# A change to a kernel

A Trainium2 kernel in raw Bass. Each change is traced through the code before it is run; then its result is given, and at the end why.

## The inputs

From the reference program:

~~~python
D_MODEL = 1024
BATCH = 1
SEQ = 128
DEPTH = 2
DEC_BATCH = 1
DEC_SEQ = 512
PAST_LEN = 128
GRID_W = 64
POOL_WINDOWS = (2, 4, 8, 16)
POOL_GROUPS = 4
POOL_GC = 128
POOL_WIDTH = POOL_GROUPS * POOL_GC
NA_HEADS = 8
NA_HEAD_DIM = 64
NA_WIDTH = NA_HEADS * NA_HEAD_DIM
NA_WIN_ROWS = 8
NA_WIN_COLS = 16
MLA_HEADS = 8
MLA_NOPE_DIM = 64
MLA_ROPE_DIM = 32
MLA_V_DIM = 64
MLA_QK_DIM = MLA_NOPE_DIM + MLA_ROPE_DIM
MLA_Q_LORA = 384
MLA_KV_LORA = 256
MLA_WIDTH = MLA_HEADS * MLA_V_DIM
N_BRANCHES = 3
BRANCH_WIDTH = 512
IN_SPLIT_SIZES = (POOL_WIDTH, NA_WIDTH, NA_WIDTH, NA_WIDTH, MLA_Q_LORA, MLA_KV_LORA, MLA_ROPE_DIM, N_BRANCHES * D_MODEL)
IN_COLS = POOL_WIDTH + 3 * NA_WIDTH + MLA_Q_LORA + MLA_KV_LORA + MLA_ROPE_DIM + N_BRANCHES * D_MODEL
N_GROUPS = 4
EXPERTS_PER_GROUP = 4
N_EXPERTS = N_GROUPS * EXPERTS_PER_GROUP
TOP_K = 2
EXPERT_FF = 256
ROPE_BASE = 10000.0
EPS = 1e-6
Q_BLOCK = 128
NEG_INF = -1e30
kernel_name = 'hybrid_diffusion_prefix_step'
~~~

The reference program's inputs, by name, type and shape:

~~~text
x_prompt: float32 [1, 128, 1024]
x_sample: float32 [1, 512, 1024]
cache_na_k: float32 [1, 2, 128, 8, 64]
cache_na_v: float32 [1, 2, 128, 8, 64]
cache_mla_ckv: float32 [1, 2, 128, 256]
cache_mla_kpe: float32 [1, 2, 128, 32]
c: float32 [1, 1024]
c_ctx: float32 [1024]
w_mod: float32 [2, 1024, 6144]
b_mod: float32 [2, 6144]
g_pre_mix: float32 [2, 1024]
g_post_mix: float32 [2, 1024]
g_pre_ffn: float32 [2, 1024]
g_post_ffn: float32 [2, 1024]
w_in: float32 [2, 1024, 5792]
w_pool: float32 [2, 4, 128, 128]
pool_scale: float32 [2, 512]
na_rpb: float32 [2, 8, 15, 31]
mla_q_norm: float32 [2, 384]
mla_w_uq: float32 [2, 384, 768]
mla_kv_norm: float32 [2, 256]
mla_w_ukv: float32 [2, 256, 1024]
w_branch: float32 [2, 3, 512, 1024]
w_out: float32 [2, 1024, 1024]
w_group_router: float32 [2, 1024, 4]
w_expert_router: float32 [2, 1024, 16]
w_exp_gate: float32 [2, 16, 1024, 256]
w_exp_up: float32 [2, 16, 1024, 256]
w_exp_down: float32 [2, 16, 256, 1024]
~~~

## The kernel

This version passes the check below. Parts that the changes do not touch are left out, as marked.

~~~python
import concourse.bass as bass
from concourse import mybir
from contextlib import ExitStack
F32 = mybir.dt.float32
U32 = mybir.dt.uint32
ALU = mybir.AluOpType
ACT = mybir.ActivationFunctionType
AX_X = mybir.AxisListType.X
ds = bass.ds
P = 128
D = 1024
KD = D // P
N_CTX, N_LAT = 128, 512
T = N_CTX + N_LAT
TT = T // P
N_CACHE = 128
KEYS = T + N_CACHE
KT = KEYS // P
DEPTH = 2
GW = 64
ROWS = N_LAT // GW
WIN = 16
NH, HD = 8, 64
NM = NH * HD // P
RD = 32
QKD = HD + RD
QL, KVL = 384, 256
QT, KVT = QL // P, KVL // P
LOW = QL + KVL + RD
MOD = 6 * D
NMOD = MOD // 512
EPS = 1e-6
NG, EG = 4, 4
NE = NG * EG
FF = 256
FT = FF // P
DR = 14
POOL_W = (2, 4, 8, 16)
PADT = 8 + N_CTX + 16 + N_LAT + 8
C_AT, L_AT = 8, 8 + N_CTX + 16
BLOCK = P
NB = (2 * T + NE * (BLOCK - 1)) // BLOCK
NB += NB % 2
NEG = -1e30
LEAST = -3e38
U_AT, NQ_AT, NK_AT, NV_AT, LOW_AT, G_AT = 0, 512, 1024, 1536, 2048, 2048 + LOW
NPAIR = 3
NSLOT = 3
SLOT = 4096
LAG_PT, LAG_PV = 2, 3
def attention_steps():
    return [(h, t) for h in range(NH) for t in range(TT)]
MERGE = [(m, n) for c in range(2) for n in range(3) for m in range(4 * c, 4 * c + 4)]
CONST_COLS = [("ident", P), ("tri", P), ("ones", P), ("mask", GW), ("rope", N_LAT), ("cos", 4 * RD), ("sin", 4 * RD),
              ("rev", TT * EG), ("tok", TT), ("blk", NB), ("edge", 4 * 16)]
MODS = [(j, 0) for j in range(4, NMOD)] + [(j, 1) for j in range(4)]
N_IN = 6
MOD_AT = {("na", 1, 0): 0, ("na", 3, 0): 1, ("na", 5, 0): 2, ("na", 7, 0): 3, ("ml", 1, 0): 4, ("ml", 3, 0): 5}
TAIL = [("y", 0), ("y", 1), ("ht", 0), ("y", 2), ("lg", 0), ("ht", 1), ("y", 3), ("lg", 1), ("ht", 2), ("y", 4),
        ("lg", 2), ("ht", 3), ("mod", 6), ("lg", 3), ("ht", 4), ("mod", 7), ("lg", 4), ("mod", 8), ("mod", 9),
        ("cnt", 0), ("mod", 10), ("mod", 11)]
def mod_before(n):
    return n - 1 if n < N_IN else n - 2 if n >= N_IN + 2 else None
# ... lines 64 to 72 left out
    def attention(kind):
        units = attention_steps()
        for i in range(len(units) + LAG_PV):
            if i < len(units):
                jobs.append((kind + "s", i))
                if (kind, *units[i]) in MOD_AT:
                    jobs.append(("mod", MOD_AT[(kind, *units[i])]))
            if 0 <= i - LAG_PT < len(units):
                jobs.append((kind + "t", i - LAG_PT))
# ... lines 82 to 88 left out
def plan_chunks():
    def mods(a, b):
        return [(("mod", n), ("mod", n)) for n in range(a, b)]
    chunks = [(("nk",), ("nk", NM - 1)), (("nv",), ("nv", TT - 1)), (("nq",), ("nq", NM - 1)), (("u",), ("u", NM - 1))]
    chunks += [(("low", 0), ("low", TT - 1)), (("low", 1), ("low", TT - 1))]
    chunks += mods(0, 4) + [(("ukv",), ("kn", NH - 1)), (("uq",), ("qm", NH - 1))] + mods(4, N_IN)
    for c in range(2):
        for n in range(3):
            chunks += [(("gate", c, n), ("gate", 4 * c + 3, n)), (("branch", c, n), ("branch", 4 * c + 3, n))]
    chunks += [(("out", 0), ("y", TT - 1)), (("out", 1), ("y", TT - 1))] + mods(N_IN, NMOD)
    return chunks
def bass_hybrid_step(nc, x0, k_cache_t, v_cache, ckv_cache_t, kpe_cache_t, c_t, mod_aux, w_mod, w_in, w_pool,
# ... lines 101 to 104 left out
    PAIR_OF = {key: i % NPAIR for i, key in enumerate(jobs)}
    USE_OF = {key: i // NPAIR + 1 for i, key in enumerate(jobs)}
    SLOT_OF = {key: i % NSLOT for i, (key, _) in enumerate(chunks)}
    FILL_OF = {key: i // NSLOT + 1 for i, (key, _) in enumerate(chunks)}
    with ExitStack() as ctx:
        sems = []
        def sem(name):
            s = ctx.enter_context(nc.semaphore(name))
            sems.append(s)
            return s
        def sb(name, shape, dt=F32):
            return ctx.enter_context(nc.sbuf_tensor(name, shape, dt))
        ring = sb("ring", [P, NSLOT * SLOT])
        hT = sb("hT", [P, KD * T])
        ysT = sb("ysT", [P, 2 * NM * T])
        NQ_W, T_W, NK_W, NV_W = NM * T, NH * DR * GW, NM * KEYS, KT * 512
        R1_W = NQ_W + T_W + NK_W + NV_W
        r1 = sb("r1", [P, R1_W])
# ... lines 123 to 133 left out
        def view(buf, at, n, **kw):
            v = buf[:, at:at + n]
            if kw:
                (name, size), = kw.items()
                v = v.rearrange(f"p ({name} z) -> p {name} z", **{name: size})
            return v
        xt = view(ysT, 0, TT * D, t=TT)
        bc1 = [view(u_sb, 0, 2 * D, a=2),
               view(r1, NQ_W + T_W + NK_W, 2 * D, a=2)]
# ... lines 143 to 173 left out
        assert NH * T + NH * KEYS + KT * 512 + 1024 <= R1_W and tail + 512 <= R1_W
        aux_na, aux_ml = view(ysT, NM * T + 2 * PADT, 1024), view(r1, R1_W - 1024, 1024)
        st_in = view(low_tm, T, 512)
        aux = [aux_na] * 4 + [aux_ml] * 2 + [view(low_tm, 0, 1024), view(low_t, 2 * D, 1024)] * 3
        modst = [st_in] * N_IN + [view(r1, tail, 512), view(pp, 2 * D, 512)] * 3
        w13 = [view(ring, (1 - s) * 6144, 4096) for s in range(2)]
        w2s = [view(ring, (1 - s) * 6144 + 4096, 2048) for s in range(2)]
        pro_w = [view(ring, i * SLOT, SLOT, k=KD) for i in range(3)] + [view(r1, 0, SLOT, k=KD)]
        pro_aux = view(r1, SLOT, 4 * 1024, a=4)
        pro_st = view(r1, 2 * SLOT, 4 * 512, a=4)
        xg = view(r1, 0, 2 * D, a=2)
        xgT = view(r1, 2 * D, 2 * D, a=2)
        yo = view(r1, 4 * D, 2 * D, a=2)
        sil = view(r1, 6 * D, 2 * FF, a=2)
        hid = view(r1, 6 * D + 2 * FF, 2 * FF, a=2)
        gb2 = view(u_sb, 0, 2 * D, a=2)
        picks = view(ysT, 0, 4 * D, a=4)
        assert 6 * D + 4 * FF <= (KD + NM + 4) * T
        at = 0
        where = {}
        for name, n in CONST_COLS:
            where[name] = (at, at + n)
            at += n
        def const(name):
            a, b = where[name]
            return cst[:, a:b]
# ... lines 200 to 204 left out
        def sm(n):
            a = sm_at[0]
            sm_at[0] += n
            assert sm_at[0] <= 1000
            return small[:, a:a + n]
        ss, rs, rstd = sm(8), sm(8), sm(8)
# ... lines 211 to 216 left out
        LG = NG + NE
        lg = sm(TT * LG).rearrange("p (t n) -> p t n", t=TT)
        def smt(n):
            return sm(TT * n).rearrange("p (t n) -> p t n", t=TT)
# ... lines 221 to 237 left out
        pair = [ctx.enter_context(nc.psum_tensor(f"pair{i}", [P, 1024], F32)) for i in range(NPAIR)]
        opair = ctx.enter_context(nc.psum_tensor("opair", [P, 1024], F32))
        MID = 512 - T // 2
        KMID = 512 - KEYS // 2
        LMID = 512 - LOW // 2
        mod_rows = nc.dram_tensor("mod_rows", [2, MOD], F32).ap()
        h2_rows = nc.dram_tensor("h2_rows", [T, D], F32).ap()
        slot_token = nc.dram_tensor("slot_token", [NB * BLOCK, 1], U32).ap()
        expert_out = nc.dram_tensor("expert_out", [NB * BLOCK, D], F32).ap()
        consts_in, x_copied, ids_zeroed, list_zeroed, rows_zeroed, cv_in, cv_ready = (
            ctx.enter_context(nc.semaphore(n)) for n in ("consts_in", "x_copied", "ids_zeroed", "list_zeroed", "rows_zeroed", "cv_in", "cv_ready"))
        pro_in = [ctx.enter_context(nc.semaphore(f"pro_in{i}")) for i in range(4)]
        pro_aux_in, pro_filled, pro_step, pro_rows, pro_stored = (
            ctx.enter_context(nc.semaphore(n)) for n in ("pro_aux_in", "pro_filled", "pro_step", "pro_rows", "pro_stored"))
        layer_done = ctx.enter_context(nc.semaphore("layer_done"))
        go = {e: ctx.enter_context(nc.semaphore("go_" + e)) for e in ("pe", "act", "dve", "pool")}
# ... lines 254 to 257 left out
        mod_row, bc_in, x_in = sem("mod_row"), sem("bc_in"), [sem(f"x_in{i}") for i in range(TT)]
        mod_stored = [sem(f"mod_stored{i}") for i in range(2)]
        bias_in, bias_masked, caches_in, small_in, kpe_in = (sem(n) for n in ("bias_in", "bias_masked", "caches_in", "small_in", "kpe_in"))
        pooled, pool_step, kpe_copied = (sem(n) for n in ("pooled", "pool_step", "kpe_copied"))
        dve_step, act_step = sem("dve_step"), sem("act_step")
        ms_ready, root_ready = sem("ms_ready"), sem("root_ready")
        sq_ready, h_ready = sem("sq_ready"), sem("h_ready")
        low_sq, low_ms, low_root, low_scaled = sem("low_sq"), sem("low_ms"), sem("low_root"), sem("low_scaled")
        caches_out, kpe_out = sem("caches_out"), sem("kpe_out")
        q_ready = sem("q_ready")
        biased, exped, scaled, pv_done, o_freed = (sem(n) for n in ("biased", "exped", "scaled", "pv_done", "o_freed"))
        merged, x2_in, gb_in, bc2_in = sem("merged"), sem("x2_in"), sem("gb_in"), sem("bc2_in")
        x2_new, h2_ready, h2_stored = sem("x2_new"), sem("h2_ready"), sem("h2_stored")
        routed_a, routed_b, chosen, slots_ready, list_in, blocks_ready = (
            sem(n) for n in ("routed_a", "routed_b", "chosen", "slots_ready", "list_in", "blocks_ready"))
        scattered, id_ready, ran_on = sem("scattered"), sem("id_ready"), sem("ran_on")
        xg_in = [sem(f"xg_in{i}") for i in range(2)]
        picked = [sem(f"picked{i}") for i in range(2)]
        up_in = [sem(f"up_in{i}") for i in range(2)]
        down_in = [sem(f"down_in{i}") for i in range(2)]
        t_filled, t_freed, h_filled, sil_ready, hid_ready, y_filled, y_read = (
            sem(n) for n in ("t_filled", "t_freed", "h_filled", "sil_ready", "hid_ready", "y_filled", "y_read"))
        yo_stored = [sem(f"yo_stored{i}") for i in range(2)]
        mixed, x_stored, sq3, ms3, root3 = (sem(n) for n in ("mixed", "x_stored", "sq3", "ms3", "root3"))
        def pair_for(eng, key):
            if USE_OF[key] > 1:
                eng.wait_ge(freed[PAIR_OF[key]], USE_OF[key] - 1)
            return pair[PAIR_OF[key]]
        def await_job(eng, key):
            eng.wait_ge(filled[PAIR_OF[key]], USE_OF[key])
            return pair[PAIR_OF[key]]
        def await_read(eng, key):
            eng.wait_ge(freed[PAIR_OF[key]], USE_OF[key])
        def await_mod_stored(eng, n):
            eng.wait_ge(mod_stored[n % 2], 16 * (n // 2 + 1))
        block = ctx.enter_context(nc.Block())
        @block.sync
        def _(sp):
# ... lines 296 to 301 left out
            sp.wait_ge(pro_rows, 4)
            sp.dma_start(mod_rows[:, 0:4 * 512].rearrange("r (b n) -> r b n", b=4), pro_st[0:2]).then_inc(pro_stored, 16)
            with sp.Fori(0, DEPTH) as L:
                def src(key):
# ... lines 306 to 321 left out
                    if kind == "gate":
                        c0 = G_AT + key[2] * D + key[1] * 512
                        return wl[:, :, c0:c0 + 512]
                    if kind == "branch":
                        w = w_branch[ds(L, 1)].rearrange("a n (k p) d -> p (a n k) d", p=P)
# ... lines 327 to 330 left out
                def store_mods(upto):
                    while stored[0] <= upto:
                        n = stored[0]
                        j = MODS[n][0]
                        sp.wait_ge(mod_row, n + 1)
                        sp.dma_start(mod_rows[:, j * 512:(j + 1) * 512], modst[n][0:2]).then_inc(mod_stored[n % 2], 16)
                        stored[0] += 1
                h2_out = h2_rows.rearrange("(t p) d -> p t d", p=P)
                for i, (key, _) in enumerate(chunks):
                    if i >= NSLOT:
                        before, last_reader = chunks[i - NSLOT]
                        await_job(sp, last_reader)
                        if before[0] == "mod":
                            store_mods(before[1])
                    if key[0] == "mod":
                        n = key[1]
                        j, ahead = MODS[n]
                        if mod_before(n) is not None:
                            store_mods(mod_before(n))
                        if n == 4:
# ... lines 351 to 390 left out
                    sp.sem_inc(go[e], 1)
        @block.scalar
        def _(act):
            act.wait_ge(cv_in, 16)
            nc.scalar.activation(cols[:, 0:2 * KD], cvraw, ACT.Silu).then_inc(cv_ready, 1)
            act.wait_ge(x_copied, 16)
            act.wait_ge(pro_stored, 16)
            with act.Fori(0, DEPTH) as L:
                def layer(t):
                    return t[ds(L, 1)]
                steps = [0]
                def chain(ins):
                    ins.then_inc(act_step, 1)
                    steps[0] += 1
                    act.wait_ge(act_step, steps[0])
                for t in range(TT):
                    act.dma_start(xt[:, t, :], x_res[t * P:(t + 1) * P, :]).then_inc(x_in[t], 16)
                for g in range(2):
                    for i, c0 in enumerate((D, 0)):
                        act.dma_start(bc1[g][:, i, :], mod_rows[g:g + 1, c0:c0 + D].partition_broadcast(P)).then_inc(bc_in, 16)
                act.dma_start(cols[:, 2 * KD:2 * KD + NM], layer(pool_scale).rearrange("a p n -> p (a n)")).then_inc(small_in, 16)
                act.dma_start(lown[:, 0:QT], layer(q_norm).rearrange("a p n -> p (a n)")).then_inc(small_in, 16)
                act.dma_start(lown[:, QT:QT + KVT], layer(kv_norm).rearrange("a p n -> p (a n)")).then_inc(small_in, 16)
                act.dma_start(view(wpool_sb, 0, NM * P, g=NM), layer(w_pool).rearrange("a g c d -> c (a g) d")).then_inc(small_in, 16)
                act.dma_start(view(router_sb, 0, KD * LG, k=KD), layer(w_router).rearrange("a (k p) n -> p (a k) n", p=P)).then_inc(small_in, 16)
                act.dma_start(nkT[:, :, T:KEYS], layer(k_cache_t).rearrange("a (m p) t -> p (a m) t", p=P)).then_inc(caches_in, 16)
                act.dma_start(nv[:, KT - 1, :], layer(v_cache).rearrange("a p n -> p (a n)")).then_inc(caches_in, 16)
                act.dma_start(ckvT[:, :, T:KEYS], layer(ckv_cache_t).rearrange("a (k p) t -> p (a k) t", p=P)).then_inc(caches_in, 16)
                act.dma_start(kpeT[HD:QKD, T:KEYS], layer(kpe_cache_t).rearrange("a p t -> p (a t)")).then_inc(caches_in, 16)
                tr = layer(rpb_rows).rearrange("a q h r c -> q (a h) r c")
                tb4 = tb.rearrange("p h (r c) -> p h r c", c=GW)
                act.dma_start(tb4[0:GW], tr[:, :, 1:1 + DR, :]).then_inc(bias_in, 16)
                act.dma_start(tb4[GW:P], tr[:, :, 0:DR, :]).then_inc(bias_in, 16)
                for t in range(TT):
                    act.wait_ge(x_in[t], 16)
                    nc.scalar.activation(hT[:, t * D:(t + 1) * D], xt[:, t, :],
                                         ACT.Square, accum_out=ss[:, t:t + 1]).then_inc(sq_ready, 1)
                    act.wait_ge(ms_ready, t + 1)
                    nc.scalar.activation(rs[:, t:t + 1], rs[:, t:t + 1], ACT.Sqrt).then_inc(root_ready, 1)
                for t in range(TT):
                    ps = await_job(act, ("xt", t))
                    nc.scalar.copy(h_t[:, :, t * P:(t + 1) * P], ps[:, :].rearrange("p (k c) -> p k c", k=KD))\
                        .then_inc(freed[PAIR_OF[("xt", t)]], 1)
                for m in range(NM):
                    ps = await_job(act, ("nk", m))
                    nc.scalar.copy(nkT[:, m, 0:T], ps[:, MID:MID + T]).then_inc(freed[PAIR_OF[("nk", m)]], 1)
                await_read(act, ("nk", NM - 1))
                act.dma_start(layer(o_nk_t).rearrange("a (m p) t -> p (a m) t", p=P), nkT[:, :, 0:N_CTX]).then_inc(caches_out, 16)
                await_read(act, ("nv", 0))
# ... lines 440 to 443 left out
                for t in range(TT):
# ... lines 445 to 447 left out
                    nc.scalar.activation(pp[:, QL:QL + KVL], ps[:, LMID + QL:LMID + QL + KVL], ACT.Square,
                                         accum_out=ss2[:, 2 * t + 1:2 * t + 2]).then_inc(low_sq, 1)
                    if t >= 2:
                        await_job(act, ("lowt", t - 2))
# ... lines 452 to 457 left out
                    act.wait_ge(low_ms, t + 1)
                    nc.scalar.activation(rs2[:, 2 * t:2 * t + 2], rs2[:, 2 * t:2 * t + 2], ACT.Sqrt).then_inc(low_root, 1)
                await_read(act, ("lowt", 0))
                act.dma_start(layer(o_ckv_t).rearrange("a (k p) t -> p (a k) t", p=P), ckvT[:, :, 0:N_CTX]).then_inc(caches_out, 16)
                units = attention_steps()
                def attention(kind, base):
                    for i in range(len(units) + LAG_PV):
# ... lines 465 to 471 left out
                        if i < len(units):
# ... lines 473 to 475 left out
                            if kind == "na" and t:
                                nc.scalar.activation(probs[i % 3][:, 0:n], probs[i % 3][:, 0:n], ACT.Exp,
                                                     bias=negms[i % 3], accum_out=rsums[i % 3]).then_inc(exped, 1)
                            else:
                                ps = pair[PAIR_OF[(kind + "s", i)]]
# ... lines 481 to 501 left out
                for g in range(2):
                    act.dma_start(gb1[:, g, :], mod_rows[g:g + 1, 2 * D:3 * D].partition_broadcast(P)).then_inc(gb_in, 16)
                for i, (m, n) in enumerate(MERGE):
                    ps = await_job(act, ("gate", m, n))
# ... lines 506 to 510 left out
                for g in range(2):
                    act.dma_start(bc2[:, 2 * g, :], mod_rows[g:g + 1, 4 * D:5 * D].partition_broadcast(P)).then_inc(bc2_in, 16)
                    act.dma_start(bc2[:, 2 * g + 1, :], mod_rows[g:g + 1, 3 * D:4 * D].partition_broadcast(P)).then_inc(bc2_in, 16)
                def tail_transposed(t):
                    ps = await_job(act, ("ht", t))
                    if t >= 2:
                        await_job(act, ("lg", t - 2))
                    nc.scalar.copy(h2T[:, t % 2, :], ps[:, :]).then_inc(freed[PAIR_OF[("ht", t)]], 1)
                def root(t, count):
                    act.wait_ge(ms3, count)
                    nc.scalar.activation(rs[:, t:t + 1], rs[:, t:t + 1], ACT.Sqrt).then_inc(root3, 1)
                for t in range(TT):
                    ps = await_job(act, ("y", t))
                    if t >= 2:
                        act.wait_ge(x2_new, t - 1)
                    nc.scalar.activation(yb[:, t % 2, :], ps[:, :], ACT.Square, accum_out=ss[:, t:t + 1]).then_inc(sq3, 1)
                    root(t, 2 * t + 1)
                    act.wait_ge(x2_new, t + 1)
                    if t >= 1:
                        act.wait_ge(sq3, 2 * t)
                    nc.scalar.activation(hT[:, 4 * D:5 * D], x2[:, t, :], ACT.Square,
                                         accum_out=ss[:, t:t + 1]).then_inc(sq3, 1)
                    root(t, 2 * t + 2)
                    if t:
# ... lines 535 to 542 left out
                for g in range(2):
                    act.dma_start(gb2[:, g, :], mod_rows[g:g + 1, 5 * D:6 * D].partition_broadcast(P)).then_inc(gb_in, 16)
                act.wait_ge(rows_zeroed, 16 * (NB - 2 * T // BLOCK))
                act.sem_inc(sil_ready, 1)
                act.sem_inc(y_read, 3)
                for s in range(2):
                    act.sem_inc(yo_stored[s], 16)
                out_blocks = expert_out.rearrange("(b p) d -> b p d", p=P)
                act.wait_ge(blocks_ready, 1)
                n_pairs = act.value_load(pair_count[0:1], min_val=1, max_val=NB // 2)
# ... lines 553 to 557 left out
                        act.wait_ge(yo_stored[s], it * 16 + 16)
                        nc.scalar.copy(yo[:, s, :], (pair[2], opair)[s][:, :]).then_inc(y_read, 1)
                        act.wait_ge(y_read, it * 2 + (s + 4))
                        act.dma_start(out_blocks[ds(it * 2 + s, 1)].rearrange("a p d -> p (a d)"), yo[:, s, :]).then_inc(yo_stored[s], 16)
                for t in range(TT):
                    act.wait_ge(mixed, t + 1)
                    nc.scalar.activation(hT[:, (t % 2) * D:(t % 2 + 1) * D], picks[:, 2 * (t % 2), :], ACT.Square,
                                         accum_out=ss[:, t:t + 1]).then_inc(sq3, 1)
                    root(t, 2 * TT + t + 1)
                    act.wait_ge(x2_new, TT + t + 1)
                    act.dma_start(x_res[t * P:(t + 1) * P, :], x2[:, t, :]).then_inc(x_stored, 16)
                act.wait_ge(x_stored, 16 * TT)
                act.wait_ge(root3, 3 * TT)
# ... lines 571 to 574 left out
        def _(dve):
            V = nc.vector
# ... lines 577 to 579 left out
            for i in range(4):
                dve.wait_ge(pro_filled, i + 1)
                V.scalar_tensor_tensor(out=pro_st[0:2, i, :], in0=pair[i // 2][0:2, (i % 2) * 512:(i % 2 + 1) * 512],
                                       scalar=float(i // 2), in1=pro_aux[0:2, i, 0:512],
# ... lines 584 to 586 left out
            with dve.Fori(0, DEPTH) as L:
                steps = [0]
                def link(ins):
                    ins.then_inc(dve_step, 1)
                    steps[0] += 1
                    dve.wait_ge(dve_step, steps[0])
                def mod_rows_of(n):
                    ps = await_job(dve, ("mod", n))
                    dve.wait_ge(aux_in[n % 2], 16 * (n // 2 + 1))
                    if mod_before(n) is not None:
                        await_mod_stored(dve, mod_before(n))
                    one = 1.0 if MODS[n][0] // 2 in (1, 4) else 0.0
                    V.scalar_tensor_tensor(out=modst[n][0:2], in0=ps[0:2, 0:512], scalar=one, in1=aux[n][0:2, 0:512],
                                           op0=ALU.add, op1=ALU.add).then_inc(freed[PAIR_OF[("mod", n)]], 1)
                    await_read(dve, ("mod", n))
                    V.tensor_tensor(modst[n][0:2], modst[n][0:2], aux[n][0:2, 512:1024], ALU.mult).then_inc(mod_row, 1)
                for t in range(TT):
                    dve.wait_ge(sq_ready, t + 1)
                    V.tensor_scalar(rs[:, t:t + 1], ss[:, t:t + 1], 1.0 / D, EPS, ALU.mult, ALU.add).then_inc(ms_ready, 1)
                    dve.wait_ge(root_ready, t + 1)
                    link(V.reciprocal(rstd[:, t:t + 1], rs[:, t:t + 1]))
                    if t == 0:
                        dve.wait_ge(bc_in, 64)
                    dve.wait_ge(x_in[t], 16)
                    rows = bc1[min(t, 1)]
                    if t >= 2:
                        await_job(dve, ("xt", t - 2))
                    link(V.scalar_tensor_tensor(out=hb[:, t % 2, :], in0=xt[:, t, :], scalar=rstd[:, t:t + 1],
                                                in1=rows[:, 0, :], op0=ALU.mult, op1=ALU.mult))
# ... lines 616 to 626 left out
                def low_transposed(t):
                    ps = await_job(dve, ("lowt", t))
                    tok = slice(t * P, (t + 1) * P)
                    V.tensor_tensor(cqT[:, :, tok], ps[:, 0:QL].rearrange("p (k c) -> p k c", k=QT),
                                    lown[:, 0:QT].unsqueeze(2).to_broadcast([P, QT, P]), ALU.mult)
                    V.tensor_tensor(ckvT[:, :, tok], ps[:, QL:QL + KVL].rearrange("p (k c) -> p k c", k=KVT),
                                    lown[:, QT:QT + KVT].unsqueeze(2).to_broadcast([P, KVT, P]), ALU.mult)
                    V.tensor_copy(kpeT[HD:QKD, tok], ps[HD:QKD, QL + KVL:QL + KVL + P])\
                        .then_inc(freed[PAIR_OF[("lowt", t)]], 1)
# ... lines 636 to 662 left out
                def attention(kind, base):
                    def maxima(i):
# ... lines 665 to 679 left out
                        else:
                            n = T if t else P
                            link(V.reduce_max(mxs[i % 2][:, 0:1], ps[:, MID:MID + n], AX_X))
                            V.tensor_scalar(negms[i % 3], mxs[i % 2][:, 0:1], -1.0 if kind == "na" else -QKD ** -0.5,
                                            None, ALU.mult).then_inc(biased, 1)
                    def normalise(i):
                        n = T if units[i][1] else P
                        h, t = units[i]
                        if kind == "na" and t:
                            dve.wait_ge(exped, h * (TT - 1) + t)
                        else:
                            await_read(dve, (kind + "s", i))
                        inv = rinv[:, i % 2:i % 2 + 1]
                        link(V.reciprocal(inv, rsums[i % 3]))
                        V.tensor_scalar(probs[i % 3][:, 0:n], probs[i % 3][:, 0:n], inv, None, ALU.mult)\
                            .then_inc(scaled, 1)
# ... lines 696 to 736 left out
                def inverse_root(t, count):
                    dve.wait_ge(sq3, count)
                    V.tensor_scalar(rs[:, t:t + 1], ss[:, t:t + 1], 1.0 / D, EPS, ALU.mult, ALU.add).then_inc(ms3, 1)
                    dve.wait_ge(root3, count)
                    link(V.reciprocal(rstd[:, t:t + 1], rs[:, t:t + 1]))
                def logits(t):
                    ps = await_job(dve, ("lg", t))
                    V.tensor_copy(lg[:, t, :], ps[:, 0:LG]).then_inc(freed[PAIR_OF[("lg", t)]], 1)
                dve.wait_ge(gb_in, 32)
                dve.wait_ge(x2_in, 16)
                for t in range(TT):
# ... lines 748 to 752 left out
                    await_read(dve, ("y", t))
                    V.tensor_tensor(x2[:, t, :], x2[:, t, :], yb[:, t % 2, :], ALU.add).then_inc(x2_new, 1)
                    inverse_root(t, 2 * t + 2)
                    if t == 0:
# ... lines 757 to 767 left out
                def wide(v, n=EG):
                    return v.to_broadcast([P, TT, n])
                rev = const("rev").rearrange("p (t n) -> p t n", t=TT)
                def first_max(values, mark, top):
                    link(V.tensor_tensor(mark, values, wide(top), ALU.is_equal))
                    link(V.tensor_tensor(w4, mark, rev, ALU.mult))
                    link(V.reduce_max(big, w4, AX_X))
                    link(V.tensor_tensor(mark, w4, wide(big), ALU.is_equal))
# ... lines 776 to 839 left out
                def transposed(b, s):
                    dve.wait_ge(t_filled, b + 3)
                    V.tensor_copy(xgT[:, s, :], pair[0][:, :]).then_inc(t_freed, 1)
                def hidden(b, s):
                    dve.wait_ge(sil_ready, b + 2)
                    V.tensor_tensor(hid[:, s, :], sil[:, s, :], pair[1][:, s * 512 + FF:s * 512 + 2 * FF], ALU.mult)\
                        .then_inc(hid_ready, 1)
# ... lines 847 to 853 left out
                    transposed(it * 2 + 2, 0)
                hidden(n_pairs * 2 - 2, 0)
                transposed(n_pairs * 2 - 1, 1)
                hidden(n_pairs * 2 - 1, 1)
                dve.wait_ge(gb_in, 64)
                def mix(t):
                    s = t % 2
                    a, b = picks[:, 2 * s, :], picks[:, 2 * s + 1, :]
                    dve.wait_ge(picked[s], 32 * (t // 2 + 1))
                    link(V.tensor_scalar(a, a, gate1[:, t, :], None, ALU.mult))
                    V.scalar_tensor_tensor(out=a, in0=b, scalar=gate2[:, t, :], in1=a, op0=ALU.mult, op1=ALU.add)\
                        .then_inc(mixed, 1)
                mix(0)
                for t in range(TT):
                    if t + 1 < TT:
                        mix(t + 1)
                    a = picks[:, 2 * (t % 2), :]
                    inverse_root(t, 2 * TT + t + 1)
                    link(V.scalar_tensor_tensor(out=a, in0=a, scalar=rstd[:, t:t + 1], in1=gb2[:, min(t, 1), :],
                                                op0=ALU.mult, op1=ALU.mult))
                    V.tensor_tensor(x2[:, t, :], x2[:, t, :], a, ALU.add).then_inc(x2_new, 1)
                dve.wait_ge(x2_new, 2 * TT)
                dve.sem_inc(layer_done, 1)
                dve.wait_ge(go["dve"], 1)
                dve.sem_clear(go["dve"])
        @block.gpsimd
        def _(pool):
            G = nc.gpsimd
            G.memset(src_ids, 0).then_inc(ids_zeroed, 1)
            pool.wait_ge(ids_zeroed, 1)
            with nc.allow_non_contiguous_dma(reason="four-byte rows"):
                pool.dma_start(slot_token.rearrange("(b p) o -> p (b o)", p=P), src_ids).then_inc(list_zeroed, 16)
            pool.wait_ge(list_zeroed, 16)
            pool.wait_ge(pro_filled, 4)
            full = expert_out.rearrange("(b p) d -> b p d", p=P)
            least = 2 * T // BLOCK
            for b in range(least, NB):
                pool.dma_start(full[b], zeros).then_inc(rows_zeroed, 16)
            pool.wait_ge(consts_in, 16)
            with pool.Fori(0, DEPTH) as L:
                steps = [0]
                def link(ins):
                    ins.then_inc(pool_step, 1)
                    steps[0] += 1
                    pool.wait_ge(pool_step, steps[0])
                pool.wait_ge(bias_in, 32)
                tbr = r1[:, NQ_W:NQ_W + T_W].rearrange("p (r c) -> p r c", c=GW)
                G.tensor_tensor(tbr, tbr, const("mask").unsqueeze(1).to_broadcast([P, NH * DR, GW]), ALU.add)\
                    .then_inc(bias_masked, 1)
                await_read(pool, ("u", NM - 1))
                await_job(pool, ("xt", TT - 1))
                edge = const("edge").rearrange("p (g a b) -> p g a b", g=NM, a=2)
                for g, w in enumerate(POOL_W):
# ... lines 907 to 926 left out
                for i in range(2 * TT):
                    pool.indirect_dma_start(slot_token, bass.IndirectOffsetOnAxis(ap=slot_ids[:, i:i + 1], axis=0),
                                            tok_ids[:, i % TT:i % TT + 1], None).then_inc(scattered, 16)
                pool.wait_ge(list_in, 16)
                pool.wait_ge(h2_stored, 16 * TT)
                pool.wait_ge(blocks_ready, 1)
                n_pairs = pool.value_load(pair_count[0:1], min_val=1, max_val=NB // 2)
                with pool.Fori(0, n_pairs) as it:
                    for s in range(2):
# ... lines 936 to 939 left out
                        pool.sem_inc(ran_on, 1)
                        pool.indirect_dma_start(xg[:, s, :], None, h2_rows,
                                                bass.IndirectOffsetOnAxis(ap=src_id[s], axis=0)).then_inc(xg_in[s], 16)
                for s in range(2):
                    pool.wait_ge(yo_stored[s], n_pairs * 16 + 16)
                pool.sem_inc(ran_on, 1)
                for t in range(TT):
                    if t >= 2:
                        pool.wait_ge(x2_new, TT + t - 1)
                    for k in range(2):
                        i = k * TT + t
                        pool.indirect_dma_start(picks[:, 2 * (t % 2) + k, :], None, expert_out,
                                                bass.IndirectOffsetOnAxis(ap=slot_ids[:, i:i + 1], axis=0))\
                            .then_inc(picked[t % 2], 16)
                pool.wait_ge(picked[0], 32 * 3)
                pool.wait_ge(picked[1], 32 * 2)
                pool.dma_reset()
                pool.sem_inc(layer_done, 1)
                pool.wait_ge(go["pool"], 1)
                pool.sem_clear(go["pool"])
        @block.tensor
        def _(pe):
            pe.wait_ge(cv_ready, 1)
            pe.wait_ge(consts_in, 16)
            for i in range(4):
                pe.wait_ge(pro_in[i], 16)
                for k in range(KD):
                    last = nc.tensor.matmul(pair[i // 2][0:2, (i % 2) * 512:(i % 2 + 1) * 512], cvec[:, k, :],
                                            pro_w[i][:, k, :], start=k == 0, stop=k == KD - 1)
                last.then_inc(pro_filled, 1)
            pe.wait_ge(pro_rows, 4)
            with pe.Fori(0, DEPTH) as L:
                def chunk(key, k, n):
                    pe.wait_ge(landed[SLOT_OF[key]], 16 * FILL_OF[key])
                    return view(ring, SLOT_OF[key] * SLOT, k * n, k=k)
                def mm(out, lhsT, rhs, first, last):
                    return nc.tensor.matmul(out, lhsT, rhs, start=first, stop=last, skip_group_check=True)
                def channels(key, w, c0, kt, rhs, width, at_, rows=P):
                    ps = pair_for(pe, key)
                    half = width // 2
                    for j in range(2):
                        for k in range(kt):
                            last = mm(ps[0:rows, at_ + j * half:at_ + (j + 1) * half], w[:, k, c0:c0 + rows],
                                      rhs[:, k, j * half:(j + 1) * half], k == 0, k == kt - 1)
                    last.then_inc(filled[PAIR_OF[key]], 1)
                def tokens(key, parts, kt, lhs, t):
                    ps = pair_for(pe, key)
                    for w, a, n in parts:
                        for k in range(kt):
                            last = mm(ps[:, a:a + n], lhs[:, k, t * P:(t + 1) * P], w[:, k, :], k == 0, k == kt - 1)
                    last.then_inc(filled[PAIR_OF[key]], 1)
                def turned(key, pieces):
                    ps = pair_for(pe, key)
                    for s, a in pieces:
                        last = nc.tensor.transpose(ps[0:s.shape[1], a:a + P], s, ident)
                    last.then_inc(filled[PAIR_OF[key]], 1)
                def modulate(n):
                    w = chunk(("mod", n), KD, 512)
                    ps = pair_for(pe, ("mod", n))
                    for k in range(KD):
                        last = mm(ps[0:2, 0:512], cvec[:, k, :], w[:, k, :], k == 0, k == KD - 1)
                    last.then_inc(filled[PAIR_OF[("mod", n)]], 1)
                for t in range(TT):
                    pe.wait_ge(h_ready, t + 1)
                    turned(("xt", t), [(hb[:, t % 2, k * P:(k + 1) * P], k * P) for k in range(KD)])
                await_read(pe, ("xt", TT - 1))
                w = chunk(("nk",), KD, 512)
                for m in range(NM):
# ... lines 1008 to 1018 left out
                def low_transposes(t):
                    pe.wait_ge(low_scaled, t + 1)
                    tm = ltm[:, t % 2, :]
                    pieces = [(tm[:, k * P:(k + 1) * P], k * P) for k in range(QT + KVT)]
                    pieces.append((tm[:, QL + KVL - HD:LOW], QL + KVL))
                    turned(("lowt", t), pieces)
# ... lines 1025 to 1047 left out
                    def transposes(i):
                        pe.wait_ge(scaled, base + i + 1)
                        n = TT if units[i][1] else 1
                        ps = pair_for(pe, (kind + "t", i))
                        for j in range(n):
                            last = nc.tensor.transpose(ps[:, j * P:(j + 1) * P], probs[i % 3][:, j * P:(j + 1) * P], ident)
                        last.then_inc(filled[PAIR_OF[(kind + "t", i)]], 1)
                    def values(i):
                        h, t = units[i]
                        await_read(pe, (kind + "t", i))
                        v = nv if kind == "na" else vm
                        p0, m = HD * (h % 2), n_pairs + h // 2
                        if i % (2 * TT) == 0 and m:
                            pe.wait_ge(o_freed, m)
                        keys = range(1, KT) if t else range(0, 1)
                        for j, kt in enumerate(keys):
                            last = mm(opair[p0:p0 + HD, t * P:(t + 1) * P], v[:, kt, h * HD:(h + 1) * HD],
                                      probT[i % 2][:, j * P:(j + 1) * P], j == 0, j == len(keys) - 1)
                        last.then_inc(pv_done, 1)
# ... lines 1067 to 1111 left out
                def out_tile(t):
                    tokens(("y", t), [(wa, 0, 512), (wb, 512, 512)], KD, mergedT, t)
                def tail_turn(t):
                    pe.wait_ge(h2_ready, t + 1)
                    turned(("ht", t), [(h2[:, t, k * P:(k + 1) * P], k * P) for k in range(KD)])
                def tail_logits(t):
                    await_read(pe, ("ht", t))
                    ps = pair_for(pe, ("lg", t))
                    for k in range(KD):
                        last = mm(ps[:, 0:LG], h2T[:, t % 2, k * P:(k + 1) * P], router_sb[:, k * LG:(k + 1) * LG],
                                  k == 0, k == KD - 1)
                    last.then_inc(filled[PAIR_OF[("lg", t)]], 1)
                def count_chosen(_):
                    pe.wait_ge(chosen, 1)
                    ps = pair_for(pe, ("cnt", 0))
                    cf = chs.rearrange("p t n -> p (t n)")
                    mm(ps[:, 0:TT * NE], tri, cf, True, True)
                    mm(ps[:, 128:128 + TT * NE], ones, cf, True, True).then_inc(filled[PAIR_OF[("cnt", 0)]], 1)
# ... lines 1130 to 1141 left out
                def gathered(b, s, rnd):
                    pe.wait_ge(xg_in[s], rnd * 16 + 16)
                    pe.wait_ge(t_freed, b + 1)
                    for k in range(KD):
                        last = nc.tensor.transpose(pair[0][:, k * P:(k + 1) * P], xg[:, s, k * P:(k + 1) * P], ident)
                    last.then_inc(t_filled, 1)
                def up(b, s, rnd):
                    pe.wait_ge(up_in[s], rnd * 32 + 32)
                    pe.wait_ge(t_freed, b + 2)
                    pe.wait_ge(hid_ready, b + 2)
                    for j in range(2 * FT):
                        w = w13[s][:, (j // FT) * 2048:(j // FT + 1) * 2048].rearrange("p (k f) -> p k f", k=KD)
                        for k in range(KD):
                            last = mm(pair[1][:, s * 512 + j * P:s * 512 + (j + 1) * P],
                                      w[:, k, (j % FT) * P:(j % FT + 1) * P], xgT[:, s, k * P:(k + 1) * P],
                                      k == 0, k == KD - 1)
                    last.then_inc(h_filled, 1)
                def down(b, s, rnd):
                    pe.wait_ge(down_in[s], rnd * 16 + 16)
                    pe.wait_ge(hid_ready, b + 4)
                    pe.wait_ge(y_read, b + 2)
                    out = (pair[2], opair)[s]
                    for j in range(2):
                        for k in range(FT):
                            last = mm(out[:, j * 512:(j + 1) * 512], hid[:, s, k * P:(k + 1) * P],
                                      w2s[s][:, k * D + j * 512:k * D + (j + 1) * 512], k == 0, k == FT - 1)
                    last.then_inc(y_filled, 1)
# ... lines 1169 to 1186 left out
def kernel(**inputs):
# ... lines 1188 to 1223 left out
    c0 = np.clip(np.arange(GW) - WIN // 2, 0, GW - WIN)
# ... lines 1225 to 1234 left out
    tiled = {
# ... lines 1236 to 1239 left out
        "rev": np.tile(np.arange(EG, 0, -1), (P, TT)),
        "tok": np.arange(TT)[None] * P + p[:, None], "blk": np.tile(np.arange(NB), (P, 1)),
# ... lines 1242 to 1244 left out
    tiled["edge"] = np.tile(np.concatenate([w / (np.clip(t + w - w // 2, 0, n) - np.clip(t - w // 2, 0, n)) for w in POOL_W]), (P, 1))
# ... lines 1246 to 1251 left out
    for name, v in ar.items():
        v = np.ascontiguousarray(v)
        arrays["in_" + name] = v
        args[name] = nc.dram_tensor("in_" + name, v.shape, mb.dt.from_np(v.dtype), kind="ExternalInput").ap()
    for name, shape in outs.items():
        args[name] = nc.dram_tensor("out_" + name, shape, mb.dt.float32, kind="ExternalOutput").ap()
# ... lines 1258 to 1265 left out
~~~

## The check

Each version is built for the chip and then run in the instruction-level simulator with its race detector on. The run must end, and the outputs must be finite and agree with the reference within bounds. A version can fail by a data race, a semaphore race, a deadlock, NaN or inf, wrong values, a read of memory that it has not written, or a refusal by the build. The simulator fills memory that was never written with NaN and refuses most reads of bytes that still belong to an earlier tile.

## Change 1, to the kernel above

~~~diff
--- before.py
+++ after.py
@@ -187,7 +187,7 @@
         sil = view(r1, 6 * D, 2 * FF, a=2)
         hid = view(r1, 6 * D + 2 * FF, 2 * FF, a=2)
         gb2 = view(u_sb, 0, 2 * D, a=2)
-        picks = view(ysT, 0, 4 * D, a=4)
+        picks = [view(ysT, 2 * t * D, 2 * D, a=2) if t < 2 else view(r1, 2 * (t - 2) * D, 2 * D, a=2) for t in range(TT)]
         assert 6 * D + 4 * FF <= (KD + NM + 4) * T
         at = 0
         where = {}
@@ -272,7 +272,7 @@
             sem(n) for n in ("routed_a", "routed_b", "chosen", "slots_ready", "list_in", "blocks_ready"))
         scattered, id_ready, ran_on = sem("scattered"), sem("id_ready"), sem("ran_on")
         xg_in = [sem(f"xg_in{i}") for i in range(2)]
-        picked = [sem(f"picked{i}") for i in range(2)]
+        picked = [sem(f"picked{i}") for i in range(TT)]
         up_in = [sem(f"up_in{i}") for i in range(2)]
         down_in = [sem(f"down_in{i}") for i in range(2)]
         t_filled, t_freed, h_filled, sil_ready, hid_ready, y_filled, y_read = (
@@ -335,6 +335,11 @@
                         sp.wait_ge(mod_row, n + 1)
                         sp.dma_start(mod_rows[:, j * 512:(j + 1) * 512], modst[n][0:2]).then_inc(mod_stored[n % 2], 16)
                         stored[0] += 1
+                sp.wait_ge(pro_stored, 16)
+                for g in range(2):
+                    for i, c0 in enumerate((D, 0)):
+                        sp.dma_start(bc1[g][:, i, :], mod_rows[g:g + 1, c0:c0 + D].partition_broadcast(P)).then_inc(bc_in, 16)
+                sp.wait_ge(x_in[TT - 1], 16)
                 h2_out = h2_rows.rearrange("(t p) d -> p t d", p=P)
                 for i, (key, _) in enumerate(chunks):
                     if i >= NSLOT:
@@ -394,7 +399,6 @@
             act.wait_ge(cv_in, 16)
             nc.scalar.activation(cols[:, 0:2 * KD], cvraw, ACT.Silu).then_inc(cv_ready, 1)
             act.wait_ge(x_copied, 16)
-            act.wait_ge(pro_stored, 16)
             with act.Fori(0, DEPTH) as L:
                 def layer(t):
                     return t[ds(L, 1)]
@@ -405,9 +409,6 @@
                     act.wait_ge(act_step, steps[0])
                 for t in range(TT):
                     act.dma_start(xt[:, t, :], x_res[t * P:(t + 1) * P, :]).then_inc(x_in[t], 16)
-                for g in range(2):
-                    for i, c0 in enumerate((D, 0)):
-                        act.dma_start(bc1[g][:, i, :], mod_rows[g:g + 1, c0:c0 + D].partition_broadcast(P)).then_inc(bc_in, 16)
                 act.dma_start(cols[:, 2 * KD:2 * KD + NM], layer(pool_scale).rearrange("a p n -> p (a n)")).then_inc(small_in, 16)
                 act.dma_start(lown[:, 0:QT], layer(q_norm).rearrange("a p n -> p (a n)")).then_inc(small_in, 16)
                 act.dma_start(lown[:, QT:QT + KVT], layer(kv_norm).rearrange("a p n -> p (a n)")).then_inc(small_in, 16)
@@ -561,7 +562,7 @@
                         act.dma_start(out_blocks[ds(it * 2 + s, 1)].rearrange("a p d -> p (a d)"), yo[:, s, :]).then_inc(yo_stored[s], 16)
                 for t in range(TT):
                     act.wait_ge(mixed, t + 1)
-                    nc.scalar.activation(hT[:, (t % 2) * D:(t % 2 + 1) * D], picks[:, 2 * (t % 2), :], ACT.Square,
+                    nc.scalar.activation(hT[:, (t % 2) * D:(t % 2 + 1) * D], picks[t][:, 0, :], ACT.Square,
                                          accum_out=ss[:, t:t + 1]).then_inc(sq3, 1)
                     root(t, 2 * TT + t + 1)
                     act.wait_ge(x2_new, TT + t + 1)
@@ -857,9 +858,8 @@
                 hidden(n_pairs * 2 - 1, 1)
                 dve.wait_ge(gb_in, 64)
                 def mix(t):
-                    s = t % 2
-                    a, b = picks[:, 2 * s, :], picks[:, 2 * s + 1, :]
-                    dve.wait_ge(picked[s], 32 * (t // 2 + 1))
+                    a, b = picks[t][:, 0, :], picks[t][:, 1, :]
+                    dve.wait_ge(picked[t], 32)
                     link(V.tensor_scalar(a, a, gate1[:, t, :], None, ALU.mult))
                     V.scalar_tensor_tensor(out=a, in0=b, scalar=gate2[:, t, :], in1=a, op0=ALU.mult, op1=ALU.add)\
                         .then_inc(mixed, 1)
@@ -867,7 +867,7 @@
                 for t in range(TT):
                     if t + 1 < TT:
                         mix(t + 1)
-                    a = picks[:, 2 * (t % 2), :]
+                    a = picks[t][:, 0, :]
                     inverse_root(t, 2 * TT + t + 1)
                     link(V.scalar_tensor_tensor(out=a, in0=a, scalar=rstd[:, t:t + 1], in1=gb2[:, min(t, 1), :],
                                                 op0=ALU.mult, op1=ALU.mult))
@@ -884,7 +884,7 @@
             with nc.allow_non_contiguous_dma(reason="four-byte rows"):
                 pool.dma_start(slot_token.rearrange("(b p) o -> p (b o)", p=P), src_ids).then_inc(list_zeroed, 16)
             pool.wait_ge(list_zeroed, 16)
-            pool.wait_ge(pro_filled, 4)
+            await_job(pool, ("nk", 0))
             full = expert_out.rearrange("(b p) d -> b p d", p=P)
             least = 2 * T // BLOCK
             for b in range(least, NB):
@@ -944,15 +944,13 @@
                     pool.wait_ge(yo_stored[s], n_pairs * 16 + 16)
                 pool.sem_inc(ran_on, 1)
                 for t in range(TT):
-                    if t >= 2:
-                        pool.wait_ge(x2_new, TT + t - 1)
                     for k in range(2):
                         i = k * TT + t
-                        pool.indirect_dma_start(picks[:, 2 * (t % 2) + k, :], None, expert_out,
+                        pool.indirect_dma_start(picks[t][:, k, :], None, expert_out,
                                                 bass.IndirectOffsetOnAxis(ap=slot_ids[:, i:i + 1], axis=0))\
-                            .then_inc(picked[t % 2], 16)
-                pool.wait_ge(picked[0], 32 * 3)
-                pool.wait_ge(picked[1], 32 * 2)
+                            .then_inc(picked[t], 16)
+                for t in range(TT):
+                    pool.wait_ge(picked[t], 32)
                 pool.dma_reset()
                 pool.sem_inc(layer_done, 1)
                 pool.wait_ge(go["pool"], 1)
~~~

### Trace

1. The diff, hunk by hunk:
- `picks` becomes a list: tiles 0 and 1 in `ysT`, tiles 2 to 4 in `r1` at 0, 2D, 4D.
- `picked` grows from 2 to TT = 5 semaphores.
- SP gains `wait_ge(pro_stored, 16)`, four `bc1` loads onto `bc_in`, and a wait on `x_in[4]`, all at layer start.
- ACT loses `act.wait_ge(pro_stored, 16)` before its loop.
- ACT loses the four `bc1` loads.
- The ACT square, DVE `mix` and DVE final scaling index `picks[t]`; `mix` waits `picked[t] >= 32`.
- Pool's prologue waits for job `("nk", 0)` in place of `pro_filled >= 4`.
- Pool's gathers lose the `x2_new` wait and use `picked[t]`; five waits close them.

2. Space and shape of `picks`. `ysT` has 2*4*640 = 5120 columns; tiles 0 and 1 use 0..4096. Tile 2 uses `r1` 0..2048, tile 3 uses 2048..4096 and tile 4 uses 4096..6144. Each view is [P, 2, 1024], so `picks[t][:, k, :]` is [P, 1024], as before. `r1` has 2560 + 7168 + 3072 + 3072 = 15872 columns. All accesses are in bounds.

3. Do the gathers overwrite live expert buffers? Tile 2 lies on `xg`, tile 3 on `xgT`, tile 4 on `yo`. Pool first waits `yo_stored[s] >= n_pairs * 16 + 16` for both s. ACT's seed is 16 and each pair adds 16 per s, so that value needs the last store of each half complete. That store follows the ACT copy, which follows the last `down`. PE runs matmuls in program order, and `down` waits `hid_ready`, made from the last `up`, which read `xgT`; that `up` needed the last transpose of `xg`. All three regions are dead by then. The question closes on the `yo_stored` waits.

4. Counts of `picked`. Tile t gets two gathers, 16 each, so 32. DVE waits 32 and Pool waits 32 on each of five. No later gather shares the semaphore, so only full landing meets the wait. With the `x2_new` wait gone, no buffer is reused within the layer: five tiles, five places. `sem(...)` puts all five in `sems`, as it did the former two. This closes.

5. `bc_in` from SP. Four loads give 64, and DVE waits `bc_in >= 64` at t = 0, so the count matches. In layer 0 SP issued the `mod_rows` store itself and now waits `pro_stored >= 16`, so the rows have landed. `pro_stored` is made outside `sem()`, and the wait is met again in layer 1. `bc1[1]` begins at `r1` column 12800, above the prologue views, which end at 10240.

6. Does `sp.wait_ge(x_in[TT - 1], 16)` hang? ACT issues the five x loads first in its loop, after `cv_in` and `x_copied`, with no wait on SP's chunk loads. The x copy cannot be awaiting this SP line if it is queued in the prologue. No cycle shows.

7. Pool's new wait. Assuming xt jobs 0..4 come first, as PE's code issues them, `("nk", 0)` is index 5: pair 2, use 2, so Pool waits `filled[2] >= 2`. PE needs `h_ready` and the nk chunk for it, neither from Pool's later work in the printed lines. Pool's layer-0 work starts after this job; bias masking is needed only by attention, and `rows_zeroed` late in ACT. PE does not need Pool before nk. The definition of `zeros` is left out, so whether its bytes survive until then is not settled here.

8. The removed `act.wait_ge(pro_stored, 16)`. What went with it besides the `bc1` order? That wait covered every ACT DMA of layer 0, since SP stores `pro_st` only after `pro_rows >= 4`. Now ACT has `cv_in`, its own Silu, and `x_copied`, then enters the loop. The loads it issues with no further wait are x, small parameters, caches, and the two bias loads into `tb4`.

9. Where do these land against the prologue's buffers in `r1`? `pro_w[3]` is `view(r1, 0, SLOT)`: 0..4096. `pro_aux` is 4096..8192. `pro_st` is 8192..10240. Pool, after `bias_in >= 32`, names the bias table as `r1[:, NQ_W:NQ_W + T_W]`: 2560..9728. So the bias loads into `tb4` cover columns 2560..4096 of `pro_w[3]`, all of `pro_aux`, and 8192..9728 of `pro_st`.

10. Is there another order between them? PE reads `pro_w[3]` at i = 3 after `pro_in[3]`; DVE reads `pro_aux` and writes `pro_st`; SP's DMA reads `pro_st` and posts `pro_stored`. ACT waits on none of `pro_in`, `pro_filled`, `pro_rows`, `pro_stored`. Could `x_copied` stand in? In SP's stream the only work after `pro_rows >= 4` and before the loop is the store, which posts `pro_stored`; Pool's printed prologue has no x copy. So `x_copied` carries no knowledge of the rows being finished. ACT's `cv_ready` increment precedes PE's prologue matmuls, so it orders in the wrong direction. Nor does queue position help: the Trainium skill's page "DMA: Bandwidth & Descriptors" says that nothing orders DMAs across the 16 engines and that the completion semaphore is the available order.

11. Do the partitions overlap? The bias loads write 0..63 and 64..127, so all 128. PE reads `pro_w[3]` over all partitions; `pro_aux[0:2]` and `pro_st[0:2]` lie in partitions 0 and 1. The overlap is in real bytes. The first x wait of ACT's compute comes after these DMAs are issued, so it delays nothing.

12. Other ACT loads: xt is in `ysT`, with no prologue view there. The key cache tail in `r1`, if `nkT` follows the table, begins at 9728 + 640 = 10368, past `pro_st`. The bias table is the one clear overlap.

13. Weighing. The `picks` change closes on `yo_stored` and per-tile counts; the SP loads close on `pro_stored`. The bias loads against the prologue matmuls, DVE steps and the `pro_st` store are ordered by nothing, in layer 0, on every run. Wrong modulation values could follow, but the race detector should meet the unordered accesses first. The forecast is a data race in `r1`.

Verdict before the run: it fails with a data race (chance of passing: 4 in 100).

### Result

The version failed with a data race.

~~~text
RaceCondition: Single-core race (core 0)
WRITE(r1) without proper synchronization with prior op READ(r1) which is PE instruction #30, but this WRITE is only synchronized with PE instructions through #0. The current op is SDMA packets on HWDGE queue of Activation (qActDynamicHW) engines 0,1,2,3,4,5,6,7,8,9,10,11,12,13,14,15 (#14 on engine 0).
Prior Instruction I-3166 :  PE Matmult out=[dt.float32@pair1_set+512:[[1024, 2], [1, 512]]] in=[dt.float32@r1_set+2560:[[15872, 128], [1, 512]], dt.float32@cols_set+10:[[29, 128], [1, 2]]] start_tensor_calc=False stop_tensor_calc=False tile_size=(128, 32) tile_position=(0, 0) 
Current Instruction I-615 : ACT DMACopy out=[dt.float32@r1_set+2560:[[15872, 64], [896, 8], [1, 896]], R64[Activation_bcreg0_lo:Activation_bcreg0_hi]] in=[dt.float32@in_rpb_rows_set:R[Activation_tmp_613][[960, 512], [1, 1], [1, 896]], R64[Activation_bcreg0_lo:Activation_bcreg0_hi]] queue=qActDynamicHW mode=Copy oob_is_err=True cce_op=AluOpType.bypass single_packet=False ant_dge_precooked=False  update:S[bias_in]+=16
~~~

## Trying a fix

Steps 8 to 10 found this fault. The WRITE is ACT's bias load I-615 into r1 from column 2560. The prior READ is PE #30, taking `pro_w[3]` at r1+2560, while PE is known only through #0. Removing `act.wait_ge(pro_stored, 16)` left them unordered; ACT needs that wait before `tb4` is loaded.

~~~diff
--- before.py
+++ after.py
@@ -410,4 +410,5 @@
                 for t in range(TT):
                     act.dma_start(xt[:, t, :], x_res[t * P:(t + 1) * P, :]).then_inc(x_in[t], 16)
+                act.wait_ge(pro_stored, 16)
                 act.dma_start(cols[:, 2 * KD:2 * KD + NM], layer(pool_scale).rearrange("a p n -> p (a n)")).then_inc(small_in, 16)
                 act.dma_start(lown[:, 0:QT], layer(q_norm).rearrange("a p n -> p (a n)")).then_inc(small_in, 16)
~~~

`pro_stored` reaches 16 after the `pro_st` store, which follows `pro_rows` and so the prologue matmuls and DVE steps; both bias loads now come after all of them. The x loads stay ahead of the wait and write only `ysT`. SP needs only those x loads from ACT, so no cycle appears, and layer 1 meets the same count. The remaining risk is Pool's later read of `zeros`, whose definition is left out, or another hidden overlap. A pass is likely. Chance of passing: 84 in 100.

The patched version passed the check.

The run confirms that ordering ACT's bias loads after `pro_stored` clears the race, with no second fault in the check; the patched version was not run on a chip. The patch cures the fault. It also holds the small and cache loads behind the store; where several of them land is left out, so whether they need the wait is not shown. "SP needs only those x loads from ACT" is false: SP's prologue store also follows ACT's `cv_ready`, through PE, and its later ring loads wait for jobs that need ACT's copies. The increment precedes the new wait, and SP issues the store before its loop, so no cycle follows.

## Why change 1 failed

A load into reused bytes must be ordered after every earlier read and write of them. Before the change, `act.wait_ge(pro_stored, 16)` held all of ACT's layer-0 loads behind the prologue. A chip would be exposed too: the Trainium skill's architecture page calls unsynchronised access to the same memory a real hazard.

The trace in hindsight. Step 9 decided it by laying the bias table over the prologue views, with step 10 showing that `x_copied` gives no cover. The result confirms the overlap with `pro_w[3]`; the overlaps with `pro_aux` and `pro_st` follow from the printed column ranges and lacked the same wait, but the message does not name them. Step 7 rested on an assumed job order and left the bytes of `zeros` open, and step 12 assumed where `nkT` lies. The patched version keeps the `("nk", 0)` wait, the new `picks` and the SP loads, and the check raised nothing against them together; none was tested alone.

To carry over. When a wait is deleted, even because the loads it seemed to serve have moved to another queue, list every later DMA and instruction that the wait ordered. Compare the bytes each one reads or writes with all earlier views of the same buffer, prologue views included, and find another order for each conflict.
